# A change to a kernel

A Trainium2 kernel in raw Bass. Each change is traced through the code before it is run; then its result is given, and at the end why.

## The inputs

From the reference program:

~~~python
D_MODEL = 1024
BATCH = 1
SEQ = 512
DEPTH = 2
N_EVEN = (DEPTH + 1) // 2
N_ODD = DEPTH // 2
HG_HEADS = 4
HG_DK = 128
HG_DV = 128
HG_WIDTH = HG_HEADS * HG_DK
HG_CHUNK = 32
CV_CH = D_MODEL - HG_HEADS * HG_DV
CV_K = 31
IN_COLS = 4 * HG_WIDTH + 2 * CV_CH
POOL_WINDOWS = (2, 4, 8, 16)
POOL_GROUPS = len(POOL_WINDOWS)
POOL_CH = D_MODEL // POOL_GROUPS
MEM_LEN = 256
XA_HEADS = 4
XA_DH = D_MODEL // XA_HEADS
D_FF = -(-(8 * D_MODEL) // (3 * 256)) * 256
ALPHA = (2 * DEPTH) ** 0.25
BETA = (8 * DEPTH) ** -0.25
LN_EPS = 1e-5
RMS_EPS = 1e-6
N_A_LAYERS = DEPTH // 2
N_B_LAYERS = DEPTH - N_A_LAYERS
GLA_HEADS = 4
GLA_KEY_DIM = D_MODEL // 2
GLA_VAL_DIM = D_MODEL
GLA_HK = GLA_KEY_DIM // GLA_HEADS
GLA_HV = GLA_VAL_DIM // GLA_HEADS
GLA_GATE_RANK = 16
GLA_GATE_NORM = 16.0
GLA_CHUNK = 64
A_PROJ = 2 * GLA_KEY_DIM + 2 * GLA_VAL_DIM + GLA_GATE_RANK
SWA_HEAD_DIM = 64
SWA_Q_HEADS = D_MODEL // SWA_HEAD_DIM
SWA_GROUP = 8
SWA_KV_HEADS = SWA_Q_HEADS // SWA_GROUP
def setup_inputs(seed=0):
    out = dict(first_inputs(seed))
    for name, value in second_inputs(seed + 1).items():
        if name != "x":
            out[name + "_2"] = value
    return out
def setup_inputs(seed=0):
    import zlib
    import numpy as np
    out = dict(_drawn_inputs(seed))
    spreads = {}
    factors = {'lb_param': 4.502,
     'mem_ln_g': 8.0,
     'mem_ln_b': 3.469,
     'hg_norm_g': 8.0,
     'cv_b': 5.804,
     'cv_ln_g': 8.0,
     'cv_ln_b': 8.0,
     'pool_scale': 6.3,
     'a_onorm_2': 4.872,
     'kv_norm_2': 8.0,
     'b_sinks_2': 35.172,
     'ln_mlp_2': 3.784,
     'ln_final_2': 7.449}
    for name, (base, spread) in spreads.items():
        noise = np.random.default_rng([zlib.crc32(name.encode()), seed]).standard_normal(out[name].shape)
        drawn = base * np.exp(spread * noise) if base else spread * noise
        out[name] = __import__('jax').numpy.asarray(drawn.astype(out[name].dtype))
    for name, factor in factors.items():
        out[name] = (out[name] * factor).astype(out[name].dtype)
    return out
~~~

## The kernel

This version passes the check below. Parts that the changes do not touch are left out, as marked.

~~~python
import math
from contextlib import ExitStack
import numpy as np
import concourse.bass as bass
from concourse import mybir
F32 = mybir.dt.float32
F32R = mybir.dt.float32r
U32 = mybir.dt.uint32
ACT = mybir.ActivationFunctionType
ALU = mybir.AluOpType
AX = mybir.AxisListType
D, T, P = 1024, 512, 128
KT = D // P
TT = T // P
MEM = 256
MT = MEM // P
UNIT = 2048
# ... lines 18 to 20 left out
HEADS = 4
ALPHA = 4.0 ** 0.25
LN_EPS, RMS_EPS = 1e-5, 1e-6
# ... lines 24 to 82 left out
FILL = {}
def plan_banks():
    used, full = [0] * 8, [0] * 8
    def fill(key, bank, unit=None):
        FILL[key] = (bank, used[bank], 0, unit, full[bank] + 1, 0)
        used[bank] += 1
        full[bank] += unit is None
# ... lines 90 to 93 left out
        for key, b, unit in fills:
# ... lines 95 to 107 left out
    def token_pair(stage, p, tiles):
        n = UNITS[stage] + 2 * p + 1
        for t in range(tiles):
            fill((stage, p, t), t if tiles == TT else 2 * (n % 2) + t, n if t == tiles - 1 else None)
    def norm(name, has_mean=True):
        if has_mean:
            fill((name, "mean"), 6)
        fill((name, "sq"), 7)
    def gla():
        for h in range(HEADS + 1):
# ... lines 118 to 131 stand in the diff
            fill((name, "kend", h), 5)
            if filler and filler[2 * h][0] == "mk0":
                pair(*filler[2 * h])
            elif filler:
                token_pair("mv0", h - 2, MT)
            if h:
                fill((name, "ssq", h - 1), 6 + (h - 1) % 2)
            fill((name, "o", h, 0), 6 + h % 2)
            fill((name, "ds", h, 0), 4)
            fill((name, "ds", h, 1), 5)
            if filler and filler[2 * h + 1][0] == "mk0":
                pair(*filler[2 * h + 1])
            fill((name, "ds", h, 2), 4)
            fill((name, "ds", h, 3), 5)
        fill((name, "ssq", HEADS - 1), 6 + (HEADS - 1) % 2)
# ... lines 147 to 154 left out
        def step(h):
            if h < HEADS:
                fill((name, "s", h, 0), 4)
                fill((name, "s", h, 1), 5)
            if h >= 2:
                for d in range(2):
                    fill((name, "o", h - 2, d), 2 * (h % 2) + d)
            if 1 <= h <= HEADS:
                fill((name, "pT", h - 1, 0), 6)
                fill((name, "pT", h - 1, 1), 7)
# ... lines 165 to 277 left out
class Tally:
    def __init__(self, eng, sem):
        self.eng, self.sem, self.n, self.i, self.per = eng, sem, 0, None, 0
    def step(self, ins):
        ins.then_inc(self.sem, 1)
        self.n += 1
        return self.n
    def wait(self, n=None):
        self.eng.wait_ge(self.sem, at(self.i, self.per, self.n if n is None else n))
# ... lines 287 to 295 left out
    def next(self, name, k=1):
        self.n[name] = self.n.get(name, 0) + k
        self.eng.wait_ge(self.sems[name], self.n[name])
# ... lines 299 to 303 left out
    "tile_ready",
# ... lines 305 to 328 left out
def build(nc, x, mem, params, consts, table, w_gk2, sinks, w, out):
    scratch = nc.dram_tensor("rel_scratch", [16, P, 384], F32, kind="Internal").ap()
    with ExitStack() as ctx:
        def sb(stack, name, shape, dt=F32):
            return stack.enter_context(nc.sbuf_tensor(name, shape, dt))
        def new_sem(name):
            return ctx.enter_context(nc.semaphore(name))
# ... lines 336 to 346 left out
        bank_free = [new_sem(f"bank_free{b}") for b in range(8)]
# ... lines 348 to 350 left out
        ident = sb(ctx, "ident", [P, P])
# ... lines 352 to 354 left out
        rtok = sb(ctx, "rtok", [P, TT])
        lbs = sb(ctx, "lbs", [P, 3, 4])
        lbm = sb(ctx, "lbm", [P, 4])
        lb0 = sb(ctx, "lb0", [P, 4])
        lb1 = sb(ctx, "lb1", [P, 4])
        rmax = sb(ctx, "rmax", [P, 2, TT])
        rsum = sb(ctx, "rsum", [P, 2, TT])
        rsnk = sb(ctx, "rsnk", [P, 2, TT])
        rinv = sb(ctx, "rinv", [P, 2, TT])
# ... lines 364 to 370 stand in the diff
        xs = sb(ctx, "xs", [P, KT, T])
        xh = sb(ctx, "xh", [P, KT, T], F32R)
        alias = ExitStack()
        kend_hg = sb(alias, "kend_hg", [P, KT, T])[:, KT // 2:, :]
        alias.close()
        xl = sb(ctx, "xl", [P, KT, T], F32R)
        pTl = sb(alias, "pTl", [P, 2, MT, T], F32R)
        alias.close()
        sum_x = sb(ctx, "sum_x", [P, T])
# ... lines 380 to 429 left out
        spare_lo = sb(spare_mem, "spare_lo", [P, UNIT], F32R)
        vh0 = sb(spare_mem, "vh0", [P, D], F32R)
        values_hi = [vh0, vh1]
        spare_mem.close()
# ... lines 434 to 440 stand in the diff
        mhh = sb(second, "mhh", [P, 2, 2, T], F32R)
        gs = sb(alias, "gs", [P, 8 * 2 * P])
        alias.close()
        mhl = sb(second, "mhl", [P, 2, 2, T], F32R)
        gla_mem = ExitStack()
        gb = sb(gla_mem, "gb", [P, HEADS, T])
        gk = sb(gla_mem, "gk", [P, HEADS, T])
        gq = sb(gla_mem, "gq", [P, HEADS, T])
        gv = sb(gla_mem, "gv", [P, TT, D])
        geb = sb(gla_mem, "geb", [P, T])
        genb = sb(gla_mem, "genb", [P, T])
# ... lines 452 to 457 left out
        gg = sb(gla_mem, "gg", [P, KT, T])
# ... lines 459 to 463 left out
        bias = sb(swa_mem, "bias", [P, 16, 2 * P])
# ... lines 465 to 473 left out
        def bank(key):
            return banks[FILL[key][0]]
        def wait_full(eng, key, i=None):
            b, _, _, unit, n, per = FILL[key]
            if unit is None:
                eng.wait_ge(bank_full[b], at(i, per, n))
            else:
                eng.wait_ge(unit_used, at(i, per, unit + 1))
        def wait_free(eng, key, i=None):
            b, n, per = FILL[key][:3]
            if n:
                eng.wait_ge(bank_free[b], at(i, per, n))
        def wait_drained(eng, key, i=None):
            b, n, per = FILL[key][:3]
            eng.wait_ge(bank_free[b], at(i, per, n + 1))
        def free(ins, key):
            ins.then_inc(bank_free[FILL[key][0]], 1)
        def col(name, k=0):
            c = COL[name] + k
            return prm[:, c:c + 1]
# ... lines 494 to 499 left out
        gated = {"ffn0": True, "ffn1": True, "mlp0": False, "mlp1": False}
        block = ctx.enter_context(nc.Block())
        @block.sync
        def _(sp):
            def load(s, n):
                sp.dma_start(w_raw[:, s, :], w[n, :, :]).then_inc(raw_loaded[s], 16)
            half = UNIT // 2
# ... lines 507 to 511 left out
            sp.dma_start(w_raw[:, 0, half:], w[0, :, half:]).then_inc(raw_loaded[0], 16)
# ... lines 513 to 515 left out
            with sp.Fori(1, N_UNITS // 2) as i:
                for s in range(2):
                    sp.wait_ge(w_lo_ready, i * 2 + (s - 1))
                    sp.dma_start(w_raw[:, s, :], w[bass.ds(i * 2 + s, 1), :, :].rearrange("a p n -> p (a n)"))\
                      .then_inc(raw_loaded[s], 16)
            for k in range(KT):
                sp.wait_ge(sem["out_ready"], k + 1)
                sp.dma_start(out[:, k, :], xs[:, k, :]).then_inc(out_stored, 16)
            sp.wait_ge(out_stored, 16 * KT)
        @block.gpsimd
        def _(pool):
# ... lines 527 to 532 stand in the diff
            pool.dma_start(prm[:, :], params).then_inc(prm_loaded, 16)
            pool.wait_ge(x_loaded[4], 16)
            pool.dma_start(mk[:, :, :], mem).then_inc(mem_loaded, 16)
            const(sum_q[:, :], "scan32", scan32_loaded)
            const(hmask[:, :], "mask32", hmask_loaded)
            const(ident[:, :], "ident", ident_loaded)
# ... lines 539 to 554 left out
            for g in range(8):
                heads = slice(2 * g, 2 * g + 2)
                pool.wait_ge(unit_used, UNITS["mlp0"] + 3 + 2 * g)
                pool.dma_start(scratch[heads, :, :], vt[heads, 0:384].unsqueeze(1).broadcast_to([2, P, 384])).then_inc(vec_stored, 16)
            pool.wait_ge(vec_stored, 8 * 16)
            for g in range(8):
                pool.wait_ge(unit_used, UNITS["mlp0"] + 20 + g)
                shifted = bass.AP(tensor=scratch.tensor, offset=2 * g * P * 384 + 127, ap=[[383, P], [P * 384, 2], [1, 2 * P]])
                pool.dma_start(bias[:, 2 * g:2 * g + 2, :], shifted).then_inc(bias_loaded, 16)
        @block.tensor
        def _(pe):
            seen = Seen(pe, sem)
            def mm(dst, a, b, start, stop):
                return pe.matmul(dst, a, b, start=start, stop=stop)
# ... lines 569 to 572 left out
            def full(ins, key):
                b, _, _, unit, _, _ = FILL[key]
                ins.then_inc(bank_full[b] if unit is None else unit_used, 1)
# ... lines 576 to 579 left out
            def tile_ready(k):
                seen.next("tile_ready")
# ... lines 582 to 692 left out
            def linear_attention(name, chunk, q, k, states, kend, kpad, v_at, dv, filler):
# ... lines 694 to 710 left out
                def open_head(h):
                    seen.next("kq_ready")
                    wait_free(pe, (name, "scores", h))
                    for t in range(TT):
                        a = slice(t * P, (t + 1) * P)
                        last = mm(bank((name, "scores", h))[:, a], k[:, h, a], q[:, h, a], True, True)
                    full(last, (name, "scores", h))
                    wait_free(pe, (name, "kend", h))
                    for t in range(TT):
                        a = slice(t * P, (t + 1) * P)
                        last = pe.transpose(bank((name, "kend", h))[:, a], kend[:, a], ident[:, :])
                    full(last, (name, "kend", h))
                for h in range(HEADS):
# ... lines 724 to 727 left out
                    wait_drained(pe, (name, "scores", h))
# ... lines 729 to 733 left out
                    wait_drained(pe, (name, "kend", h))
                    def state_steps(t):
                        key = (name, "ds", h, t)
                        wait_free(pe, key)
                        for c in range(cpt):
                            if t * cpt + c == T // chunk - 1:
                                break
                            last = mm(bank(key)[:, c * w_:(c + 1) * w_], kpad[:, t, c * P:(c + 1) * P],
                                      v_at(t, h * w_, w_), True, True)
                        full(last, key)
                    def across_chunks(t):
                        wait_drained(pe, (name, "ds", h, t))
                        for c in range(t * cpt, (t + 1) * cpt):
                            if c == 0:
                                continue
                            a = slice(c * chunk, (c + 1) * chunk)
                            for d in range(dv):
                                s = (c % slots) * w_ + d * P
                                end = c == T // chunk - 1
                                last = mm(bank((name, "o", h, d))[:, a], states[:, s:s + P], q[:, h, a], False, end)
                                if end:
                                    full(last, (name, "o", h, d))
                        if t == 1 and filler:
                            last.then_inc(sem["inter_done"], 1)
                    if filler:
# ... lines 759 to 763 left out
                        across_chunks(1)
                        state_steps(3)
                    else:
                        for t in range(TT):
                            state_steps(t)
                        across_chunks(0)
                        across_chunks(1)
                    across_chunks(2)
                    across_chunks(3)
# ... lines 773 to 778 stand in the diff
                        step(j - 2)
                    feature_unit(stage, j, ready=ready if j == 0 else None)
                for s in range(2, steps):
                    step(s)
            def out_tiles(l, tiles):
# ... lines 784 to 837 left out
            def chunks(name, ready):
                U, base, gate = UNITS[name], chunk_base[name], gated[name]
                hh, hl = (fhh, fhl) if gate else (mhh, mhl)
                src = xtile if gate else ytile
# ... lines 842 to 933 left out
            def pool_values(g):
# ... lines 935 to 937 left out
                for half in range(2):
                    wait_free(pe, ("pool", "z", g, half))
# ... lines 940 to 950 left out
            def pool_means(g):
                for half in range(2):
                    wait_drained(pe, ("pool", "z", g, half))
# ... lines 954 to 988 left out
            for m in range(2):
                wait_free(pe, ("gq", 0, m))
# ... lines 991 to 999 left out
                    last = mm3(bank(("gq", 0, m))[:, :], weights(c + 1, k * 256 + m * P, P), xtile(k), k == 0, k == KT - 1)
# ... lines 1001 to 1008 left out
            for t in range(TT):
                last = mm(bank(("r0", "tok"))[:, t:t + 1], rstd[:, t * P:(t + 1) * P], ident[:, 0:1], True, True)
            full(last, ("r0", "tok"))
            pe.wait_ge(wgk_loaded, 16)
            for h in range(HEADS):
                wait_free(pe, ("gkz", h))
                full(mm(bank(("gkz", h))[:, :], wgk[96:128, h * P:(h + 1) * P], glow[96:128, :], True, True), ("gkz", h))
            feature_unit("gk", 0)
            feature_unit("gk", 1)
            for j in range(4):
# ... lines 1019 to 1029 stand in the diff
            def relative_values():
                pe.wait_ge(onehot_loaded, 16)
                pe.wait_ge(table_loaded, 16)
                wait_free(pe, ("vec", 0))
                full(mm(bank(("vec", 0))[0:16, 0:384], tab[:, :], kk[0:33, 0, 0:384], True, True), ("vec", 0))
            def tile_and_sums(name, behind=4):
                def ready(k):
                    tile_ready(k)
# ... lines 1038 to 1141 left out
        def _(act):
            seen = Seen(act, sem)
            steps = Tally(act, act_steps)
            def give(ins, name):
                ins.then_inc(sem[name], 1)
            def split_hi(c, i=None, per=0, ahead=0):
# ... lines 1148 to 1150 left out
                if c in SPARE:
# ... lines 1152 to 1154 left out
                    act.activation(spare_hi[:, :], w_raw[:, c % 2, :], ACT.Copy).then_inc(w_hi_ready, 1)
# ... lines 1156 to 1158 left out
                act.activation(w_hi[:, c % 2, :], w_raw[:, c % 2, :], ACT.Copy).then_inc(w_hi_ready, 1)
            def drain(key, dst, src, func=ACT.Copy, i=None, **kw):
                wait_full(act, key, i)
                free(act.activation(dst, src, func, **kw), key)
            def drain_pair(stage, j, dst, n=T, func=ACT.Copy, **kw):
                for m in range(2):
                    drain((stage, j, m), dst(m), bank((stage, j, m))[:, 0:n], func, **kw)
            def split_low_rank():
                c = UNITS["glr"]
                act.wait_ge(raw_loaded[c % 2], 16 * (c // 2 + 1))
                act.activation(glr_hi[:, :], w_raw[:, c % 2, 0:KT * P], ACT.Copy).then_inc(w_hi_ready, 1)
            def high(k, src, scale=None, dst=None):
                kw = {} if scale is None else {"scale": scale}
                give(act.activation((xh if dst is None else dst)[:, k, :], src, ACT.Copy, **kw), "x_hi")
# ... lines 1173 to 1176 left out
            def inverse_root(dst, name):
                steps.step(act.activation(dst, dst, ACT.Ln))
                steps.wait()
# ... lines 1180 to 1199 left out
            def apply_norm(param, l, then, n, stage=None, between=None):
                def copy_out(j):
# ... lines 1202 to 1204 left out
                    else:
                        f = 512 * "ab".index(stage[3])
                        for t in range(MT * j):
                            drain((stage, 0, t), mv1[:, t * D + f:t * D + f + T], bank((stage, 0, t))[:, :])
                for k in range(KT):
# ... lines 1210 to 1220 left out
                    give(act.activation(xs[:, k, :], xs[:, k, :], ACT.Identity, scale=col(f"{param}_g{l}", k),
                                        bias=col(f"{param}_b{l}", k)), "xn_ready")
# ... lines 1223 to 1245 left out
            def chunks(name, final_squares=True):
# ... lines 1247 to 1251 left out
                def up(tag, c, chunk, i=None):
                    if not (gate and tag == "first"):
                        split_hi(c + 1, i, per)
                    if gate:
                        for m in range(2):
                            key = (name, tag, "g", m)
                            drain(key, sil[:, m, :], bank(key)[:, :], ACT.Silu, i)
                        split_hi(c + 2, i, per)
                    for m in range(2):
                        if gate:
                            wait_drained(act, (name, tag, "u", m), i)
                            src = hid[:, m, :]
                        else:
                            act.wait_ge(sem["hf_ready"], at(i, 4, 2 * (base - 2 * FFN_CHUNKS + chunk) + m + 1))
                            src = hid[:, chunk % 2, m, :]
# ... lines 1267 to 1295 left out
            def linear_attention(name, chunk, b_, eb, kend, kpad, scale, dv, out_tile, filler, last_values, before_last=None):
                def prepare(h):
                    if h == 0:
                        seen.next("b_ready", HEADS)
                    if h:
                        seen.next("kq_ready")
                        wait_full(act, (name, "kend", h - 1))
                    give(act.activation(eb[:, :], b_[:, h, :], ACT.Exp, scale=scale), "eb_ready")
                    give(act.activation(kend[:, :], b_[:, h, :], ACT.Exp, scale=-scale), "eb_ready")
                def unit(j):
                    if filler:
# ... lines 1307 to 1311 left out
                        else:
                            for t in range(MT * (jj % 2)):
                                f = t * D + jj // 2 * T
                                drain((stage, jj // 2, t), mv[:, f:f + T], bank((stage, jj // 2, t))[:, :])
                def finish(h):
                    wait_drained(act, (name, "ssq", h))
                    inverse_root(rstd[:, :], "rstd_ready")
                def outputs(h):
                    for d in range(dv):
                        seen.next("y_ready")
                        high(dv * h + d, out_tile(h, d))
# ... lines 1323 to 1325 left out
                for h in range(HEADS):
# ... lines 1327 to 1351 left out
                    for d in range(dv):
                        drain((name, "o", h, d), out_tile(h, d), bank((name, "o", h, d))[:, :])
                if filler:
                    split_hi(UNITS["mixo"] + 1)
                else:
                    outputs(HEADS - 2)
                finish(HEADS - 1)
# ... lines 1359 to 1364 stand in the diff
                    if j >= 2:
                        step(j - 2)
                    drain_unit(j)
                for s in range(2, steps):
                    step(s)
            def cross_attention(l):
                name = f"xa{l}"
                def step(h):
                    if h >= 2:
                        for mt in range(MT):
                            key = (name, "pT", h - 2, mt)
                            wait_full(act, key)
                            give(act.activation(pT[:, h % 2, mt, :], bank(key)[:, :], ACT.Copy), "pT_hi")
                    if h < MT:
                        if h == 0:
                            wait_drained(act, ("mv1b", 0, 1) if l else ("mv0", 1, 1))
                        give(act.activation(values_hi[h][:, :], values[l][:, h * D:(h + 1) * D], ACT.Copy), "values_hi")
                    if h < HEADS:
                        seen.next("rowmax_ready")
                        for t in range(TT):
                            key = (name, "s", h, t // 2)
                            last = act.activation(pr[:, h % 2, t, :], bank(key)[:, (t % 2) * MEM:(t % 2 + 1) * MEM], ACT.Exp,
                                                  bias=rmax[:, h % 2, t:t + 1], accum_out=rsum[:, h % 2, t:t + 1])
                            if t % 2:
                                free(last, key)
                    if h >= 2:
                        for d in range(2):
                            key = (name, "o", h - 2, d)
                            wait_full(act, key)
                            high(2 * (h - 2) + d, bank(key)[:, :])
# ... lines 1395 to 1405 left out
            act.activation(w_hi[:, 0, UNIT // 2:], w_raw[:, 0, UNIT // 2:], ACT.Copy).then_inc(w_hi_ready, 1)
# ... lines 1407 to 1444 left out
            steps.wait()
# ... lines 1446 to 1450 left out
            def values_out():
                for t in range(TT):
                    drain(("v", 0, t), hv[:, t, :], bank(("v", 0, t))[:, :])
# ... lines 1454 to 1462 left out
            for k in range(4):
                seen.next("zn_ready")
                steps.step(act.activation(cacc[:, k, :], cacc[:, k, :], ACT.Silu, scale=col("cv_g", k), bias=col("cv_lb", k)))
                steps.wait()
# ... lines 1467 to 1469 left out
            for l in range(2):
# ... lines 1471 to 1473 left out
                queries_ahead(lambda j: j and split_hi(UNITS[f"xq{l}"] + j + 1),
                              lambda j: drain_pair(f"xq{l}", j, lambda m: qf[:, 2 * j + m, :], scale=0.0625),
# ... lines 1476 to 1482 left out
                if l == 0:
                    n = UNITS[FILLER["ffnn0"]] + 2
                    seen.skip("tile_ready", POOL_TILES)
                    def values_out(g):
                        for half in range(2):
                            key = ("pool", "z", g, half)
                            drain(key, zt[:, g, 2 * half:2 * half + 2, :],
                                  bank(key)[:, :].rearrange("p (t n) -> p t n", t=2))
                    def scaled(k):
                        seen.next("tile_ready")
# ... lines 1493 to 1529 left out
            for h in range(HEADS):
# ... lines 1531 to 1536 left out
                steps.wait()
                steps.step(act.activation(t, t, ACT.Exp, scale=-1.0))
                steps.wait()
# ... lines 1540 to 1542 left out
            for j in range(4):
                split_hi(UNITS["gg"] + j + 1)
                for m in range(2):
                    wait_drained(act, ("gg", j, m))
# ... lines 1547 to 1550 left out
            def gated_values_out(p):
                for t in range(TT):
                    key = ("gv", p, t)
                    drain(key, gv[:, t, p * T:(p + 1) * T], bank(key)[:, :], scale=rtok[:, t:t + 1])
            split_hi(UNITS["gv"] + 1)
            split_hi(UNITS["gv"] + 2)
# ... lines 1557 to 1564 stand in the diff
            split_hi(UNITS["sk"] + 1)
            for k in range(KT):
                high(k, xs[:, k, :], col("mix2_g1", k), yh)
            split_hi(UNITS["sv"] + 1)
# ... lines 1569 to 1572 left out
            def swa(it):
                if it >= 2:
                    lo = P if it % 2 == 0 else 0
                    for j in range(2):
                        key = ("swa", "pT", it - 2, j)
                        drain(key, spT[:, it % 2, j, lo:T], bank(key)[:, lo:T])
                if it < SWA_ITEMS:
                    hp, nn = it // 2, it % 2
                    for j in range(2):
                        wait_drained(act, ("swa", "s", it, j))
                        for n in range(2):
                            lo = P if 2 * nn + n == 0 else 0
                            s_ = mh[:, it % 2, j, n * 256 + lo:(n + 1) * 256]
                            act.activation(s_, s_, ACT.Exp, scale=-1.0, bias=rmax[:, it % 2, 2 * j + n:2 * j + n + 1],
                                           accum_out=rsum[:, it % 2, 2 * j + n:2 * j + n + 1])
                        h = 2 * hp + j
                        give(act.activation(rsnk[:, it % 2, 2 * j:2 * j + 2], rmax[:, it % 2, 2 * j:2 * j + 2], ACT.Exp,
                                            bias=skb[:, h:h + 1]), "e_ready")
# ... lines 1591 to 1601 left out
            drain(("svT", 0), vt[:, :], bank(("svT", 0))[:, :])
# ... lines 1603 to 1609 left out
        def _(dve):
# ... lines 1611 to 1613 left out
            def give(ins, name):
                ins.then_inc(sem[name], 1)
                made[name] = made.get(name, 0) + 1
# ... lines 1617 to 1633 left out
            def rest(k, src, gain=None, hi=None, lo=None):
                h, l = (xh if hi is None else hi)[:, k, :].bitcast(F32), (xl if lo is None else lo)[:, k, :]
                seen.next("x_hi")
                if gain is None:
                    return dve.tensor_tensor(l, src, h, ALU.subtract)
                return dve.scalar_tensor_tensor(l, src, gain, h, ALU.mult, ALU.subtract)
# ... lines 1640 to 1680 left out
                            give(rest(k, xs[:, k, :], col(gain, k), yh, yl), "tile_ready")
                        sums_behind(k, keys, has_mean, 0 if gain else 1)
                    for k in () if not gain or j == n_units - 1 else (2 * j, 2 * j + 1):
                        give(rest(k, xs[:, k, :], col(gain, k), yh, yl), "tile_ready")
# ... lines 1685 to 1690 left out
            def add(k, key, alpha=None, i=None):
# ... lines 1692 to 1708 left out
            def normalise(name, n, x_at, tiles, then, unit=None, stage=None, split_behind=None, ahead=4):
# ... lines 1710 to 1728 left out
                for k in range(tiles):
                    if k == tiles - 1:
                        wait_drained(dve, key)
                    else:
                        steps.wait(centred[k])
# ... lines 1734 to 1747 left out
                give(rest(k, xs[:, k, :]), "tile_ready")
            def scale_residual():
# ... lines 1750 to 1752 left out
                steps.wait()
# ... lines 1754 to 1819 left out
            def conv_taps(pair):
                done = [0, 0]
                for j in range(TAPS):
                    for m in range(2):
# ... lines 1824 to 1828 left out
                        else:
                            dve.wait_ge(dve_steps, done[m])
                            ins = dve.scalar_tensor_tensor(a, u, wj, a, ALU.mult, ALU.add)
# ... lines 1832 to 1841 left out
            def linear_attention(name, chunk, q, k, b_, eb, kend, mask, states, dv, out_tile, gate_at, gain_at, filler, after_first=None, before_last=None):
# ... lines 1843 to 1846 left out
                def prepare(h):
                    dec = hdec[:, h % 2, 0:nch]
                    seen.next("eb_ready", 2)
                    dve.tensor_tensor(q[:, h, :], q[:, h, :], eb[:, :], ALU.mult)
                    steps.step(dve.tensor_copy(dec, eb[:, :].rearrange("p (c t) -> p c t", t=chunk)[:, :, chunk - 1]))
                    steps.step(dve.tensor_tensor(k[:, h, :], k[:, h, :], kend[:, :], ALU.mult))
                    steps.wait()
                    give(dve.tensor_tensor(kend[:, :].rearrange("p (c t) -> p c t", t=chunk),
                                           k[:, h, :].rearrange("p (c t) -> p c t", t=chunk),
                                           dec.unsqueeze(2).broadcast_to([P, nch, chunk]), ALU.mult), "kq_ready")
# ... lines 1857 to 1860 left out
                def state_steps(h, t):
                    key = (name, "ds", h, t)
                    dec = hdec[:, h % 2, :]
                    wait_full(dve, key)
                    n = min(cpt, nch - 1 - t * cpt)
                    for c in range(n):
                        i = t * cpt + c
                        src = bank(key)[:, c * w_:(c + 1) * w_]
                        to = states[:, ((i + 1) % slots) * w_:((i + 1) % slots + 1) * w_]
                        if t == 2 and c == n - 1 and nch > slots:
                            seen.next("inter_done")
                        if i == 0:
                            ins = dve.tensor_copy(to, src)
                        else:
                            ins = dve.scalar_tensor_tensor(to, states[:, (i % slots) * w_:(i % slots + 1) * w_],
                                                           dec[:, i:i + 1], src, ALU.mult, ALU.add)
                        if c == n - 1:
                            free(ins, key)
                            wait_drained(dve, key)
                        else:
                            steps.step(ins)
                            steps.wait()
                def normed(h):
                    seen.next("rstd_ready")
                    for d in range(dv):
                        o = out_tile(h, d)
                        steps.step(dve.tensor_tensor(o, o, rstd[:, :], ALU.mult))
                        steps.wait()
                        give(dve.scalar_tensor_tensor(o, o, gain_at(h, d), gate_at(h, d), ALU.mult, ALU.mult), "y_ready")
                def outputs(h):
                    for d in range(dv):
                        give(rest(dv * h + d, out_tile(h, d)), "tile_ready")
# ... lines 1893 to 1932 left out
                else:
                    outputs(HEADS - 2)
                mean_square((name, "ssq", HEADS - 1), w_)
                taps(99)
                if before_last:
# ... lines 1938 to 1943 stand in the diff
                    if 2 <= h < HEADS + 2:
                        for mt in range(MT):
                            key = (name, "pT", h - 2, mt)
                            seen.next("pT_hi")
                            free(dve.tensor_tensor(pTl[:, h % 2, mt, :], bank(key)[:, :], pT[:, h % 2, mt, :].bitcast(F32),
                                                   ALU.subtract), key)
                    if 1 <= h <= HEADS:
# ... lines 1951 to 1954 left out
                        steps.wait()
# ... lines 1956 to 1961 left out
                    if h < HEADS:
# ... lines 1963 to 1968 left out
                        steps.wait()
# ... lines 1970 to 1984 left out
                give(rest(k, xs[:, k, :]), "tile_ready")
# ... lines 1986 to 1988 left out
                give(rest(k, xs[:, k, :]), "tile_ready")
            dve.wait_ge(w_hi_ready, 1)
            first_rest(slice(UNIT // 2, UNIT)).then_inc(w_lo_ready, 1)
            for k in range(4, KT):
                give(rest(k, xs[:, k, :]), "tile_ready")
# ... lines 1994 to 1996 left out
            steps.wait()
            steps.step(dve.tensor_tensor(lbm[:, :], lbm[:, :], lbp[:, 2, :], ALU.max))
            steps.wait()
# ... lines 2000 to 2002 left out
            steps.wait()
            steps.step(dve.tensor_tensor(lbm[:, :], lbm[:, :], lbs[:, 2, :], ALU.add))
            steps.wait()
            steps.step(dve.reciprocal(lbm[:, :], lbm[:, :]))
            steps.wait()
            steps.step(dve.tensor_tensor(lb0[:, :], lbs[:, 0, :], lbm[:, :], ALU.mult))
            steps.wait()
# ... lines 2010 to 2020 left out
            def memory_sums():
# ... lines 2022 to 2025 left out
                steps.wait()
# ... lines 2027 to 2030 left out
                steps.wait()
# ... lines 2032 to 2065 left out
            steps.wait()
# ... lines 2067 to 2076 left out
                give(dve.tensor_tensor_scan(hb[:, h, :], sum_q[:, :], hb[:, h, :], 0.0, ALU.mult, ALU.add), "b_ready")
# ... lines 2078 to 2145 left out
                give(dve.tensor_tensor_scan(gb[:, h, :], scan64[:, :], gb[:, h, :], 0.0, ALU.mult, ALU.add), "b_ready")
            for j in range(2):
                split_lo(UNITS["gk"] + j + 1)
                for m in range(2):
                    key = ("gk", j, m)
                    wait_full(dve, key)
                    free(dve.tensor_tensor(gk[:, 2 * j + m, :], bank(key)[:, :], rstd[:, :], ALU.mult), key)
            for j in range(4):
                split_lo(UNITS["gg"] + j + 1)
                for m in range(2):
                    key = ("gg", j, m)
                    wait_full(dve, key)
# ... lines 2158 to 2169 stand in the diff
            wait_full(dve, key)
            free(dve.tensor_scalar(vt[0:16, 0:384], bank(key)[0:16, 0:384], -1.0, None, ALU.mult), key)
            seen.next("rstd_ready")
            chunks("mlp0", False)
            for k in range(KT):
                give(rest(k, xs[:, k, :], col("mix2_g1", k), yh, yl), "tile_ready")
# ... lines 2176 to 2194 left out
            steps.wait()
            dve.wait_ge(bias_loaded, 8 * 16)
            def swa(it):
                if 1 <= it <= SWA_ITEMS:
                    g = it - 1
                    for j in range(2):
# ... lines 2201 to 2203 left out
                        steps.wait()
                        steps.step(dve.reciprocal(d_, d_))
                        steps.wait()
# ... lines 2207 to 2249 left out
def pack_weights(i):
# ... lines 2251 to 2259 left out
    ab, gla, kv = i["ab_w_in"][0], i["a_w_in_2"][0], i["w_kv_2"]
# ... lines 2261 to 2325 left out
~~~

## The check

Each version is built for the chip and then run in the instruction-level simulator with its race detector on. The run must end, and the outputs must be finite and agree with the reference within bounds. A version can fail by a data race, a semaphore race, a deadlock, NaN or inf, wrong values, a read of memory that it has not written, or a refusal by the build. The simulator fills memory that was never written with NaN and refuses most reads of bytes that still belong to an earlier tile.

## Change 1, to the kernel above

~~~diff
--- before.py
+++ after.py
@@ -118,14 +118,13 @@
             if h < HEADS:
                 fill(("gla", "scores", h), 4)
                 fill(("gla", "kend", h), 5)
+                fill(("gla", "o", h, 0), 6)
+                fill(("gla", "o", h, 1), 7)
+                for i in range(2 * TT - 1):
+                    fill(("gla", "ds", h, i), i % 4)
             if h:
-                fill(("gla", "ssq", h - 1), 3)
-            if h == HEADS:
-                break
-            fill(("gla", "o", h, 0), 6)
-            fill(("gla", "o", h, 1), 7)
-            for t in range(TT):
-                fill(("gla", "ds", h, t), t)
+                for d in range(2):
+                    fill(("gla", "oT", h - 1, d), 4 + d)
     def linear_attention(name, filler):
         for h in range(HEADS):
             fill((name, "scores", h), 4)
@@ -364,7 +363,8 @@
         hdec = sb(ctx, "hdec", [P, 2, 16])
         hmask = gmask = sb(ctx, "mask", [P, P])
         nskb = sb(ctx, "nskb", [P, 16])
-        sb(ctx, "row_pad", [P, 120])
+        eps = sb(ctx, "eps", [P, 1])
+        sb(ctx, "row_pad", [P, 119])
         w_raw = sb(ctx, "w_raw", [P, 2, UNIT])
         w_hi = sb(ctx, "w_hi", [P, 2, UNIT], F32R)
         w_lo = sb(ctx, "w_lo", [P, 2, UNIT], F32R)
@@ -434,7 +434,9 @@
         first.close()
         second = ExitStack()
         mh = sb(second, "mh", [P, 2, 2, T])
-        kend_gla = sb(alias, "kend_gla", [P, TT, 2 * P])[:, :, :]
+        kT = sb(alias, "kT", [P, TT * P])
+        osq = sb(alias, "osq", [P, 2, 2 * P])
+        osc = sb(alias, "osc", [P, TT, 2 * P])
         alias.close()
         spT = sb(alias, "spT", [P, 2, 2, T])
         alias.close()
@@ -527,6 +529,7 @@
             def const(dst, name, signal, rows=P):
                 c = CCOL[name]
                 pool.dma_start(dst, consts[0:rows, c:c + dict(CONSTS)[name]]).then_inc(signal, 16)
+            pool.memset(eps[:, :], RMS_EPS)
             pool.memset(ones[:, :], 1.0).then_inc(ones_ready, 1)
             pool.wait_ge(ones_ready, 1)
             pool.memset(cu[:, :, 0:TAPS - 1], 0.0).then_inc(ones_ready, 1)
@@ -773,6 +776,72 @@
                 if filler:
                     square_sum(HEADS - 1)
                 return square_sum
+            def gated_attention():
+                def open_head(h):
+                    seen.next("kq_ready")
+                    wait_free(pe, ("gla", "scores", h))
+                    for t in range(TT):
+                        a = slice(t * P, (t + 1) * P)
+                        last = mm(bank(("gla", "scores", h))[:, a], gk[:, h, a], gq[:, h, a], True, True)
+                    full(last, ("gla", "scores", h))
+                    wait_free(pe, ("gla", "kend", h))
+                    for t in range(TT):
+                        a = slice(t * P, (t + 1) * P)
+                        last = pe.transpose(bank(("gla", "kend", h))[:, a], genb[:, a], ident[:, :])
+                    full(last, ("gla", "kend", h))
+                def within_chunks(h):
+                    wait_drained(pe, ("gla", "scores", h))
+                    for half in range(2):
+                        key = ("gla", "o", h, half)
+                        wait_free(pe, key)
+                        for s in range(2):
+                            t = 2 * half + s
+                            mm(bank(key)[:, s * 2 * P:(s + 1) * 2 * P], sum_x[:, t * P:(t + 1) * P],
+                               gv[:, t, h * 2 * P:(h + 1) * 2 * P], s == 0, False)
+                def state_steps(h, t):
+                    for c in range(2):
+                        if 2 * t + c == 2 * TT - 1:
+                            continue
+                        key = ("gla", "ds", h, 2 * t + c)
+                        wait_free(pe, key)
+                        r = slice(64 * c, 64 * c + 64)
+                        full(mm(bank(key)[:, 0:2 * P], kT[r, t * P:(t + 1) * P],
+                                gv[r, t, h * 2 * P:(h + 1) * 2 * P], True, True), key)
+                def across_chunks(h, t):
+                    key = ("gla", "o", h, t // 2)
+                    for c in range(2):
+                        i = 2 * t + c
+                        if i == 0:
+                            continue
+                        wait_drained(pe, ("gla", "ds", h, i - 1))
+                        last = mm(bank(key)[64 * c:64 * c + 64, (t % 2) * 2 * P:(t % 2 + 1) * 2 * P], gq[:, h, i * 64:(i + 1) * 64],
+                                  gs[:, (i % 8) * 2 * P:(i % 8 + 1) * 2 * P], False, t % 2 == 1)
+                    if t % 2:
+                        full(last, key)
+                def feature_major(h):
+                    for half in range(2):
+                        wait_drained(pe, ("gla", "o", h, half))
+                    for d in range(2):
+                        key = ("gla", "oT", h, d)
+                        wait_free(pe, key)
+                        for t in range(TT):
+                            last = pe.transpose(bank(key)[:, t * P:(t + 1) * P], osc[:, t, d * P:(d + 1) * P], ident[:, :])
+                        full(last, key)
+                for h in range(HEADS):
+                    open_head(h)
+                    within_chunks(h)
+                    wait_drained(pe, ("gla", "kend", h))
+                    state_steps(h, 0)
+                    state_steps(h, 1)
+                    if h:
+                        feature_major(h - 1)
+                    across_chunks(h, 0)
+                    state_steps(h, 2)
+                    across_chunks(h, 1)
+                    state_steps(h, 3)
+                    across_chunks(h, 2)
+                    across_chunks(h, 3)
+                return feature_major
             def queries_ahead(stage, step, steps, ready):
                 for j in range(4):
                     if j >= 2:
@@ -1019,11 +1088,11 @@
                 feature_unit("gg", j)
             for j in range(4):
                 token_half("gv", j // 2, j % 2, xtile, TT)
-            head_squares = linear_attention("gla", 64, gq, gk, gs, genb, kend_gla, lambda t, c, n: gv[:, t, c:c + n], 2, None)
+            last_head = gated_attention()
             def head_tile(k):
+                if k == 2:
+                    last_head(HEADS - 1)
                 tile_ready(k)
-                if k == 1:
-                    head_squares(HEADS - 1)
             for j in range(3):
                 feature_unit("go", j, ready=head_tile if j == 0 else None)
             last_unit("go", 3)
@@ -1359,6 +1428,49 @@
                 if before_last:
                     before_last()
                 outputs(HEADS - 1)
+            def gated_attention(last_values):
+                def prepare(h):
+                    if h == 0:
+                        seen.next("b_ready", HEADS)
+                    if h:
+                        seen.next("kq_ready")
+                        wait_full(act, ("gla", "kend", h - 1))
+                    give(act.activation(geb[:, :], gb[:, h, :], ACT.Exp, scale=1.0 / 16.0), "eb_ready")
+                    give(act.activation(genb[:, :], gb[:, h, :], ACT.Exp, scale=-1.0 / 16.0), "eb_ready")
+                def scaled_rows(h, half):
+                    key = ("gla", "o", h, half)
+                    r = rinv[:, h % 2, 2 * half:2 * half + 2]
+                    wait_full(act, key)
+                    for s in range(2):
+                        t = 2 * half + s
+                        last = act.activation(osq[:, s, :], bank(key)[:, s * 2 * P:(s + 1) * 2 * P], ACT.Square,
+                                              accum_out=rsum[:, h % 2, t:t + 1])
+                    steps.step(last)
+                    steps.wait()
+                    steps.step(act.activation(r, rsum[:, h % 2, 2 * half:2 * half + 2], ACT.Ln, scale=1.0 / (2 * P), bias=eps[:, :]))
+                    steps.wait()
+                    steps.step(act.activation(r, r, ACT.Exp, scale=-0.5))
+                    steps.wait()
+                    for s in range(2):
+                        t = 2 * half + s
+                        last = act.activation(osc[:, t, :], bank(key)[:, s * 2 * P:(s + 1) * 2 * P], ACT.Copy,
+                                              scale=rinv[:, h % 2, t:t + 1])
+                    free(last, key)
+                def outputs(h):
+                    for d in range(2):
+                        wait_drained(act, ("gla", "oT", h, d))
+                        high(2 * h + d, mh[:, h % 2, d, :])
+                prepare(0)
+                last_values()
+                for h in range(HEADS):
+                    drain(("gla", "kend", h), kT[:, :], bank(("gla", "kend", h))[:, :])
+                    if h + 1 < HEADS:
+                        prepare(h + 1)
+                    if h:
+                        outputs(h - 1)
+                    scaled_rows(h, 0)
+                    scaled_rows(h, 1)
+                outputs(HEADS - 1)
             def queries_ahead(split, drain_unit, step, steps):
                 for j in range(4):
                     split(j)
@@ -1557,8 +1669,7 @@
             gated_values_out(0)
             split_hi(UNITS["gv"] + 3)
             split_hi(UNITS["gv"] + 4)
-            linear_attention("gla", 64, gb, geb, genb, kend_gla, 1.0 / 16.0, 2, lambda h, d: mh[:, h % 2, d, :], None,
-                             lambda: gated_values_out(1))
+            gated_attention(lambda: gated_values_out(1))
             residual(pair_keys("go"), UNITS["go"], 4, None, gain="mlp2_g0")
             rms_stats("r1")
             chunks("mlp0")
@@ -1938,6 +2049,60 @@
                     before_last()
                 normed(HEADS - 1)
                 outputs(HEADS - 1)
+            def gated_attention():
+                def prepare(h):
+                    dec = hdec[:, h % 2, 0:8]
+                    seen.next("eb_ready", 2)
+                    dve.tensor_tensor(gq[:, h, :], gq[:, h, :], geb[:, :], ALU.mult)
+                    steps.step(dve.tensor_copy(dec, geb[:, :].rearrange("p (c t) -> p c t", t=64)[:, :, 63]))
+                    steps.step(dve.tensor_tensor(gk[:, h, :], gk[:, h, :], genb[:, :], ALU.mult))
+                    steps.wait()
+                    give(dve.tensor_tensor(genb[:, :].rearrange("p (c t) -> p c t", t=64),
+                                           gk[:, h, :].rearrange("p (c t) -> p c t", t=64),
+                                           dec.unsqueeze(2).broadcast_to([P, 8, 64]), ALU.mult), "kq_ready")
+                def state_steps(h, t):
+                    for c in range(2):
+                        i = 2 * t + c
+                        if i == 2 * TT - 1:
+                            continue
+                        key = ("gla", "ds", h, i)
+                        src = bank(key)[:, 0:2 * P]
+                        to = gs[:, ((i + 1) % 8) * 2 * P:((i + 1) % 8 + 1) * 2 * P]
+                        wait_full(dve, key)
+                        if i == 0:
+                            free(dve.tensor_copy(to, src), key)
+                        else:
+                            wait_drained(dve, ("gla", "ds", h, i - 1))
+                            free(dve.scalar_tensor_tensor(to, gs[:, (i % 8) * 2 * P:(i % 8 + 1) * 2 * P], hdec[:, h % 2, i:i + 1],
+                                                          src, ALU.mult, ALU.add), key)
+                def gated(h):
+                    for d in range(2):
+                        key = ("gla", "oT", h, d)
+                        wait_full(dve, key)
+                        free(dve.scalar_tensor_tensor(mh[:, h % 2, d, :], bank(key)[:, :], col("onorm", d), gg[:, 2 * h + d, :],
+                                                      ALU.mult, ALU.mult), key)
+                def outputs(h):
+                    for d in range(2):
+                        give(rest(2 * h + d, mh[:, h % 2, d, :]), "tile_ready")
+                prepare(0)
+                for h in range(HEADS):
+                    key = ("gla", "scores", h)
+                    wait_full(dve, key)
+                    free(dve.copy_predicated(sum_x[:, :].rearrange("p (t s) -> p t s", t=TT),
+                                             gmask[:, :].bitcast(U32).unsqueeze(1).broadcast_to([P, TT, P]),
+                                             bank(key)[:, :].rearrange("p (t s) -> p t s", t=TT)), key)
+                    state_steps(h, 0)
+                    state_steps(h, 1)
+                    if h:
+                        gated(h - 1)
+                    if h + 1 < HEADS:
+                        prepare(h + 1)
+                    state_steps(h, 2)
+                    state_steps(h, 3)
+                    if h:
+                        outputs(h - 1)
+                gated(HEADS - 1)
+                outputs(HEADS - 1)
             def cross_attention(l):
                 name = f"xa{l}"
                 def step(h, unit=None):
@@ -2158,12 +2323,10 @@
                     free(dve.tensor_tensor(gg[:, 2 * j + m, :], bank(key)[:, :], rstd[:, :], ALU.mult), key)
             dve.memset(sum_x[:, :], 0.0)
             dve.wait_ge(gmask_loaded, 16)
-            give(dve.memset(kend_gla, 0.0), "kpad_ready")
             for j in range(4):
                 split_lo(UNITS["gv"] + j + 1)
             seen.next("gate_ready")
-            linear_attention("gla", 64, gq, gk, gb, geb, genb, gmask[:, :], gs, 2, lambda h, d: mh[:, h % 2, d, :],
-                             lambda h, d: gg[:, 2 * h + d, :], lambda h, d: col("onorm", d), None)
+            gated_attention()
             residual(pair_keys("go"), UNITS["go"], 4, False, gain="mlp2_g0")
             mean_square(("r1", "sq"), D)
             key = ("vec", 0)
~~~

### Trace

1. Hunks in order.
- Plan: `gla` now gives scores bank 4, kend 5, `o` halves 6 and 7, seven `ds` fills in banks `i % 4`, and `oT` of head h-1 in 4 and 5. The `ssq` fills go.
- `eps` [P,1] is taken from `row_pad` (120 to 119 words).
- `kend_gla` becomes `kT`, `osq`, `osc` in the same alias slot.
- Pool: a memset of `eps` ahead of the `ones` memset.
- PE: `gated_attention` replaces `linear_attention` for gla, and the last head's hook moves to k == 2.
- ACT: exponentials, kT drain, row statistics, `osc`, `high`.
- DVE: decay, state recurrence, gating, rest; the `kpad_ready` memset goes.

2. Space. `row_pad` 119 + `eps` 1 = 120 words, unchanged. The alias slot was 4 x 256 x 4 = 4096 B. It is now 2048 (kT) + 2048 (osq) + 4096 (osc) = 8192 B. The slot is followed by `mhh`, 2 x 2 x 512 x 4 = 8192 B, at the same start, so nothing live beyond `mhh` is overlaid. `gs` lies over `mhl`, which starts after it. `mhh` is first needed in mlp0, after `go`. The tenants of the earlier `first` stack are left out. The new ACT writes come after gv's matmuls.

3. Does the plan order match PE order per bank? For h = 1, bank 4: plan has scores(1), then oT(0,0). PE does `open_head(1)`, then `feature_major(0)`. For h = 3: scores(3), oT(2,0), and the plan's h == 4 pass adds oT(3,0). Bank 5 is the same with kend. Bank 0 per head: ds 0, 4; bank 1: 1, 5; bank 2: 2, 6; bank 3: 3. PE issues 0..3, then 4, 5, then 6. Orders agree.

4. The last `oT` is planned before `go` but issued after k = 0 and 1 of go's first unit. If go's pair used bank 4 or 5, its wait would need a free that never comes. `pair`'s bank lines are left out; `token_pair` uses 0-3, and cross attention puts its `s` fills in 4 and 5 amid query pairs. No printed line puts go in 4 or 5.

5. Intra-chunk product. `sum_x` block t holds [s, t], from k as stationary and q as moving. `mm(bank, sum_x, gv)` yields [token, 256]. With s == 0, start clears the whole bank's bits over 128 partitions. With s == 1, start is False on columns 256..511, whose bits are clear, so it overwrites, as the Trainium skill's PSUM page describes. Across-chunk products then add on partitions 0-63 or 64-127, bits set. Chunk 0 is skipped, having no prior state. Column groups not ended by stop are harmless on the chip: last_mm changes nothing there. The old code also set stop only at its final chunk, but the fact rests on the flag's behaviour.

6. State products: `kT[r, ...]` is [64 tokens, 128 keys], `gv[r, ...]` is [64, 256], both starting at partition 0 or 64, which are legal row positions. Output is [128, 256] in one bank. Do two row tiles write one bank concurrently? c = 0 goes to bank 0 or 2, c = 1 to 1 or 3. Returning to bank 0 with ds 4 waits until ds 0 was freed. No collision.

7. State slots. i = 0 writes slot 1, i = 3 reads slot 3 and writes 4, i = 6 writes slot 7. Across i reads slot i after `wait_drained(("gla","ds",h,i-1))`. DVE's RAW between steps is closed by the same semaphore. Head h+1's write of slot 1 waits on ds(h+1,0) full, issued by PE after `across_chunks(h,3)`; matmuls complete in program order, so the reads are done.

8. gv readiness. Head 0 reads columns 0..255, drained with p = 0; PE's p = 1 tiles waited for those banks. Heads 2 and 3 need p = 1, drained in `last_values`. Head 0's ds 0..3 wait for all four banks 0-3 to be free, which covers those drains.

9. kT and genb. ACT overwrites kT for head h after kend(h) is full; PE issued that transpose after `state_steps(h-1,3)`. ACT overwrites genb in `prepare(h+1)` after kq_ready and kend(h) full, so both readers are done. DVE overwrites genb after `steps.wait()` covers gk's read. `hdec` alternates parity. The decay at `[:, :, 63]` is each chunk's last exponential.

10. sum_x for head h+1 is written after scores(h+1) full, which follows `within_chunks(h)` on PE. The zero memset is earlier on DVE, and `prepare(0)` waits for later DVE steps. The masked copy is then published through bank 4's free.

11. ACT rows. Both squares write disjoint halves of `osq` with accumulators rsum[t]. The step on the second, ScalarE being strict FIFO, covers the first; `steps.wait()` precedes Ln. Ln uses scale 1/256 and bias 1e-6, then Exp with -0.5, each waited, so the `rinv` pointer scale is fresh. `free(last, key)` releases the bank after both copies. PSUM reads are fp32 by ScalarE, legal.

12. Who writes eps before the read? Pool, immediately before the `ones` memset carrying ones_ready. Each Q7 core takes its share of eps before ones, so completion of ones on all eight implies eps. ACT reaches gla after banks built from `ones` by PE sums. The exact ACT wait is left out, but the dependence runs through those sums.

13. osc reuse. Head h's copies come after `outputs(h-1)`, which waits for oT(h-1) drained, so PE's transposes are over. PE reads osc only after both `o` halves are drained.

14. mh. `gated(h)` writes parity h%2 from one PSUM input and SBUF `gg`, legal. Previous readers are ACT `high` and DVE `rest` of h-2; that rest waited x_hi, and DVE's later waits on its own `ds` frees in `state_steps` cover it. ACT reads after the oT drain. DVE `rest` reads after x_hi, itself after that drain, so the same-engine RAW is ordered.

15. Cycle hunt, h = 1. PE open_head(1) needs kq_ready(1) from DVE iteration 0, which needs ACT prepare(1), which needs kend(0) full. ACT drains kend(1) after scaled_rows(0), which needs PE across(0,3) and DVE ds6(0), already before. PE feature_major(0) needs scaled_rows(0). DVE gated(0) needs that oT, then prepare(2). ACT `outputs(0)` comes after its own prepare(2), needs gated(0), and releases DVE outputs(0). No cycle.

16. The tail. PE go k = 0, 1 use tiles of head 0. At k == 2 PE waits scaled_rows(3), behind ACT outputs(2), behind gated(2) in DVE iteration 3. Then oT(3), gated(3), outputs(3) give tiles 6, 7. tile_ready totals 8. Weight splits `gv+4` remain on both sides.

17. Removed signals: y_ready, rstd_ready and kpad_ready for gla lose producer and consumer together where printed; b_ready 4, eb_ready 2 per head and kq_ready 1 per head stay balanced. ACT's old kpad wait lies in left-out lines but is no longer called for gla.

18. Values: the feature transpose gives [128 features, 512 tokens] at d, matching `col("onorm", d)` and `gg[:, 2*h+d]`. The mean runs over the head's 256 values.

19. Weighing: no printed line yields a fault. The riskiest access is osc/kT reuse over `mhh`, closed by the oT drain wait in `outputs` and kend's full wait. Left-out pair banks and eps's visibility carry residual risk. The forecast is that the check passes.

Verdict before the run: it passes the check (chance of passing: 85 in 100).

### Result

The version passed the check. It also gave the right result on a Trainium2 chip.

## Why change 1 passed

A near version failed with a data race:

~~~text
PsumBankConflict: PSUM bank conflict (core 0): DVE READ(bank0) and the earlier PE WRITE(bank0) both use PSUM bank 0, partitions 0-31, and nothing orders them: the earlier instruction is PE instruction #6493 and engine DVE is only synchronized with PE instructions through #6491.
Prior Instruction I-5048 :  PE Matmult wait:S[bank_free0]>=53 out=[dt.float32@bank0_set+256:[[512, 128], [1, 256]]] in=[dt.float32@gv_set+1024:[[4096, 64], [1, 256]], dt.float32@kT_set+128:[[512, 64], [1, 128]]] start_tensor_calc=True stop_tensor_calc=True tile_size=(64, 128) tile_position=(0, 0)  update:S[bank_full0]++1
[cut]
~~~

From that version to this one:

~~~diff
--- before.py
+++ after.py
@@ -122,8 +122,8 @@
                 fill(("gla", "o", h, 1), 7)
                 for i in range(2 * TT - 1):
-                    fill(("gla", "ds", h, i), i % 2)
+                    fill(("gla", "ds", h, i), i % 4)
             if h:
                 for d in range(2):
-                    fill(("gla", "oT", h - 1, d), 2 + d)
+                    fill(("gla", "oT", h - 1, d), 4 + d)
     def linear_attention(name, filler):
         for h in range(HEADS):
@@ -804,8 +804,7 @@
                             continue
                         key = ("gla", "ds", h, 2 * t + c)
-                        b, n = FILL[key][:2]
-                        pe.wait_ge(bank_free[b], n - (t > 0))
+                        wait_free(pe, key)
                         r = slice(64 * c, 64 * c + 64)
-                        full(mm(bank(key)[:, (t % 2) * 2 * P:(t % 2 + 1) * 2 * P], kT[r, t * P:(t + 1) * P],
+                        full(mm(bank(key)[:, 0:2 * P], kT[r, t * P:(t + 1) * P],
                                 gv[r, t, h * 2 * P:(h + 1) * 2 * P], True, True), key)
                 def across_chunks(h, t):
@@ -2068,5 +2067,5 @@
                             continue
                         key = ("gla", "ds", h, i)
-                        src = bank(key)[:, (t % 2) * 2 * P:(t % 2 + 1) * 2 * P]
+                        src = bank(key)[:, 0:2 * P]
                         to = gs[:, ((i + 1) % 8) * 2 * P:((i + 1) % 8 + 1) * 2 * P]
                         wait_full(dve, key)
~~~

One place that breaks easily, as the near version shows, is the reuse of a `ds` bank while DVE still reads an earlier state product. Here `fill(("gla", "ds", h, i), i % 4)` puts chunks 0 to 3 in four banks. `wait_free(pe, key)` makes chunk 4, the next user of bank 0, wait until DVE has freed chunk 0.

The near version used `i % 2`, split each bank into column halves by `t % 2`, and waited only for `n - (t > 0)`. The message names a 64-row matmul from `kT_set+128` into `bank0_set+256`, which is t = 1, c = 0, chunk 2. Its wait was `bank_free0>=53`. The full count was therefore 54, and the missing free was that of chunk 0. DVE was synchronised only through PE #6491, likely chunk 0, while #6493 wrote the other half. The DVE read is likely chunk 0's `src`, since the message does not print it.

The deciding rule is on the Trainium skill's PSUM page: two engines must not use one bank and quadrant at once, disjoint columns included. The message applies it to partitions 0-31. The near version on a chip: not run. The passing version was right on the chip.

The trace in hindsight. The forecast was right. Step 6 decided it: ds 4 in bank 0 waits until ds 0 was freed. Its question concerned two row tiles, and the DVE read against a PE write was not raised, though the same wait closes it. Step 7 closed the state slots separately. Step 19 ranked `osc`/`kT` reuse highest and did not name the `ds` banks. Step 4 rested on left-out `pair` bank lines, step 12 on ACT's unseen wait behind `eps`, and step 2 on the left-out `first` tenants. The pass settles for this version that go's banks cause no deadlock and that the checker sees no fault in the alias slot or `eps`.

To carry over. When a change packs two products into column halves of one PSUM bank, or moves them between banks, check that the writer's free count includes the other engine's last read of that whole bank; disjoint columns do not separate TensorE and VectorE.
